# A change to a kernel

A Trainium2 kernel in raw Bass. Each change is traced through the code before it is run; then its result is given, and at the end why.

## The inputs

From the reference program:

~~~python
D_MODEL = 1024
BATCH = 1
SEQ = 256
DEPTH = 2
CHUNK = 64
SB_BLOCK = 128
EPS = 1e-6
GLA_HEADS = 4
GLA_HEAD_K = 64
GLA_HEAD_V = 128
GLA_DK = GLA_HEADS * GLA_HEAD_K
GLA_DV = GLA_HEADS * GLA_HEAD_V
GLA_GATE_RANK = 16
GLA_GATE_NORMALIZER = 16.0
SB_HEADS = 8
SB_HEAD_DIM = 64
SB_D = SB_HEADS * SB_HEAD_DIM
MIX_WIDTH = GLA_DV + SB_D
IN_WIDTH = 2 * GLA_DK + 2 * GLA_DV + GLA_GATE_RANK + 3 * SB_D
CONV_WIDTH = 31
D_FF = -(-8 * D_MODEL // (3 * 256)) * 256
N_EVEN = (DEPTH + 1) // 2
N_ODD = DEPTH // 2
DEPTH_2 = 1
GRID_W = 64
CTX_LEN = 256
MLA_HEADS = 4
MLA_Q_LORA = 256
MLA_KV_LORA = 128
MLA_NOPE = 128
MLA_ROPE = 64
MLA_V = 128
MLA_WIDTH = MLA_HEADS * MLA_V
ROPE_BASE = 10000.0
ATTN_BLOCK = 128
HG_HEADS = 4
HG_K = 128
HG_V = 64
HG_WIDTH = HG_HEADS * HG_V
HG_CHUNK = 64
FN_GROUPS = 4
FN_GROUP_DIM = 64
FN_WIDTH = FN_GROUPS * FN_GROUP_DIM
MIX_WIDTH_2 = MLA_WIDTH + HG_WIDTH + FN_WIDTH
FFN_HIDDEN = -(-8 * D_MODEL // (3 * 256)) * 256
O_CQ = 0
def setup_inputs(seed=0):
    out = dict(first_inputs(seed))
    for name, value in second_inputs(seed + 1).items():
        if name != "x":
            out[name + "_2"] = value
    return out
def setup_inputs(seed=0):
    import zlib
    import numpy as np
    out = dict(_drawn_inputs(seed))
    spreads = {}
    factors = {'hy_sb_q_norm': 4.834,
     'hy_sb_k_norm': 5.265,
     'cv_b_pw1': 5.537,
     'cv_b_dw': 2.832,
     'cv_ln_b': 5.964,
     'cv_b_pw2': 3.645,
     'ctx_2': 3.852,
     'b_mod_2': 2.721,
     'norm1_g_2': 8.0,
     'norm2_g_2': 16.706,
     'q_norm_g_2': 8.0,
     'kv_norm_g_2': 8.0,
     'hg_norm_g_2': 8.0}
    for name, (base, spread) in spreads.items():
        noise = np.random.default_rng([zlib.crc32(name.encode()), seed]).standard_normal(out[name].shape)
        drawn = base * np.exp(spread * noise) if base else spread * noise
        out[name] = __import__('jax').numpy.asarray(drawn.astype(out[name].dtype))
    for name, factor in factors.items():
        out[name] = (out[name] * factor).astype(out[name].dtype)
    return out
~~~

## The kernel

This version passes the check below. Parts that the changes do not touch are left out, as marked.

~~~python
from contextlib import ExitStack
import numpy as np
P = 128
D, T, KT = 1024, 256, 8
FT = 22
BLK = 16
UNIT = BLK * P
SLOTS, RAW_SLOTS = 3, 2
CHUNK = 64
TAPS = 31
EPS = 1e-6
N_IN1, N_OUT, N_PW1, N_IN2 = 12, 4, 8, 11
N_FFN = 33
MODB = 48
# ... lines 15 to 17 left out
U_FFN = [U_OUT1 + N_OUT, 0, 0]
U_PW1 = U_FFN[0] + N_FFN
U_PW2 = U_PW1 + N_PW1
# ... lines 21 to 34 left out
CST = {"ones": (0, 128), "blk": (128, 128), "ident": (256, 128)}
# ... lines 36 to 46 left out
def program(nc, A):
# ... lines 48 to 51 left out
    with ExitStack() as ctx:
        sems = {}
        def S(name):
            if name not in sems:
                sems[name] = ctx.enter_context(nc.semaphore(name))
            return sems[name]
        base = -(-nc.sbuf_base // 64) * 64
        def at(name, kib, cols, dt=F32, parts=P):
            return nc.alloc_sbuf_tensor_at(name, [parts, cols], dt, offset=base + int(kib * 1024))
        raw = at("raw", 0, RAW_SLOTS * UNIT)[:, :].rearrange("p (s n) -> p s n", s=RAW_SLOTS)
        w_hi = at("w_hi", 16, SLOTS * UNIT, F32R)[:, :].rearrange("p (s n) -> p s n", s=SLOTS)
        w_lo = at("w_lo", 40, SLOTS * UNIT, F32R)[:, :].rearrange("p (s n) -> p s n", s=SLOTS)
# ... lines 64 to 67 left out
        HN = at("HN", 112, KT * T)[:, :].rearrange("p (k t) -> p k t", k=KT)
# ... lines 69 to 78 left out
        cst2 = at("cst2", 190, N_CS2)[:, :]
# ... lines 80 to 82 left out
        def prm(name, i=0, n=1):
            return par[:, PAR[name][0] + i:PAR[name][0] + i + n]
        ones, blk, ident = (cst[:, CST[n][0]:CST[n][0] + 128] for n in ("ones", "blk", "ident"))
        def c2(name):
            return cst2[:, CS2[name][0]:CS2[name][0] + CS2[name][1]]
        PS = ctx.enter_context(nc.psum_tensor("PS", [P, 8, 512], F32))[:, :, :]
        def banks(a, b):
            return PS[:, a:b, :].rearrange("p b n -> p (b n)")
        PROJ = at("PROJ", 156, N_IN1 * 512)[:, :].rearrange("p (u n) -> p u n", u=N_IN1)
        QKN = at("QKN", 180, 4 * 512)[:, :]
# ... lines 93 to 115 stand in the diff
        CTX = at("CTX", 168, KT * T)[:, :].rearrange("p (k t) -> p k t", k=KT)
        MU = at("MU", 176, T)[:, :]
        ZF = at("ZF", 156, 4096)[:, :].rearrange("p (d s h t) -> p d s h t", d=2, s=2, h=4)
# ... lines 119 to 134 left out
        MXS = at("MXS", 130, 32)[:, :]
# ... lines 136 to 165 left out
        def split_hi(act, u, slot, rslot, n):
            act.wait_ge(S(f"raw_loaded{rslot}"), n * 16)
            if not (isinstance(u, int) and u < SLOTS):
                act.wait_ge(S("unit_done"), u - (SLOTS - 1))
            nc.scalar.activation(w_hi[:, slot, :], raw[:, rslot, :], ACT.Copy).then_inc(S("hi_done"), 1)
        def split_lo(dve, u, slot, rslot):
            dve.wait_ge(S("hi_done"), u + 1)
            dve.tensor_tensor(w_lo[:, slot, :], raw[:, rslot, :], w_hi[:, slot, :].bitcast(F32),
                              ALU.subtract).then_inc(S("lo_done"), 1)
        def hi(act, u):
            if u < UNITS:
                split_hi(act, u, u % SLOTS, u % RAW_SLOTS, u // RAW_SLOTS + 1)
        def lo(dve, u):
            if u < UNITS:
                split_lo(dve, u, u % SLOTS, u % RAW_SLOTS)
# ... lines 181 to 186 left out
        def feature_unit(slot, outs, src, wait_k=None):
            for nb in range(2):
                for k in range(KT):
                    if nb == 0 and wait_k is not None:
                        wait_k(k)
                    H, L = wblk(slot, nb * KT + k)
                    last = split_mm(outs[nb], H, L, a_hi[:, k, src, :], a_lo[:, k, src, :], k == 0, k == KT - 1)
            return last
        def token_unit(slot, outs):
            for s, t, out in outs:
                for k in range(KT):
                    wh, wl = (w[:, slot, k * 256:(k + 1) * 256] for w in (w_hi, w_lo))
                    xh, xl = (a[:, k, s, t * P:(t + 1) * P] for a in (a_hi, a_lo))
                    nc.tensor.matmul(out, xh, wh, start=k == 0, stop=False)
                    nc.tensor.matmul(out, xl, wh, start=False, stop=False)
                    last = nc.tensor.matmul(out, xh, wl, start=False, stop=k == KT - 1)
            return last
# ... lines 204 to 287 left out
        def out_units_pe(pe, u0, event, update):
            for j in range(N_OUT):
# ... lines 290 to 293 left out
                outs = [PS[:, 4 + j % 2, nb * T:(nb + 1) * T] for nb in range(2)]
# ... lines 295 to 297 left out
        def ffn_pe(pe, f, event):
            u0 = U_FFN[f]
# ... lines 300 to 303 left out
            def gate_up(u, slot, fb, j, first=False):
# ... lines 305 to 307 left out
                outs = [PS[:, 4 + fb, g * T:(g + 1) * T] for g in range(2)]
                feature_unit(slot, outs, 0, (lambda k: wait_act(pe, event, k)) if first else None)\
                    .then_inc(S("unit_done"), 1)
            def down(u, slot, j, par_):
                pe.wait_ge(S("lo_done"), u + 1)
                for kk in range(2):
                    pe.wait_ge(S("h_lo_done"), (j + f * PAIRS) * 2 + kk + 1)
                    for nb in range(KT):
                        H, L = wblk(slot, kk * KT + nb)
# ... lines 317 to 331 left out
        def ffn_act(act, f):
            u0 = U_FFN[f]
# ... lines 334 to 355 left out
        def ffn_dve(dve, f, gate=None):
            u0 = U_FFN[f]
# ... lines 358 to 382 left out
            dve.wait_ge(S("unit_done"), u0 + N_FFN)
            for j in range(4):
                if gate is None:
                    ks = slice(2 * j, 2 * j + 2)
                    dve.tensor_tensor(X[:, ks, :], X[:, ks, :], PS[:, j, :].rearrange("p (k t) -> p k t", k=2),
                                      ALU.add).then_inc(S("x_updated"), 1)
                else:
                    for e in range(2):
                        k = 2 * j + e
# ... lines 392 to 400 stand in the diff
        @block.sync
        def _(sp):
            sp.dma_start(X.rearrange("p k t -> p (k t)"), A["xT"]).then_inc(S("x_loaded"), 16)
            for u in range(RAW_SLOTS):
                sp.dma_start(raw[:, u, :], raw_ap(u)).then_inc(S(f"raw_loaded{u}"), 16)
            with sp.Fori(0, UNITS // RAW_SLOTS - 1) as i:
                for s in range(RAW_SLOTS):
                    sp.wait_ge(S("lo_done"), i * RAW_SLOTS + (s + 1))
                    sp.dma_start(raw[:, s, :], raw_ap(i * RAW_SLOTS + (RAW_SLOTS + s)))\
                        .then_inc(S(f"raw_loaded{s}"), 16)
            sp.wait_ge(S("norm_hn"), 64)
            sp.dma_start(A["out"], HN.rearrange("p k t -> p (k t)")).then_inc(S("out_stored"), 16)
            sp.wait_ge(S("out_stored"), 16)
        @block.tensor
        def _(pe):
            def mod_blocks(a, b):
                for m in range(a, b):
                    pe.wait_ge(S(f"mod_loaded{m % 2}"), 16 * (m // 2 + 1))
                    if m == 0:
                        pe.wait_ge(S("csl_done"), 1)
                    for k in range(KT):
                        i = nc.tensor.matmul(PS[:, 7, 2 * m:2 * m + 2], modraw[:, m % 2, k * P:(k + 1) * P],
# ... lines 423 to 429 stand in the diff
                pe.wait_ge(S("norm_hn"), k + 1)
# ... lines 431 to 470 stand in the diff
                    i = nc.tensor.matmul(
                        PS[half(h % 2), n % 2, ((n // 2) * 2 + h // 2) * P:((n // 2) * 2 + h // 2 + 1) * P],
                        KTOK[r, (n // 2) * T + h * 64:(n // 2) * T + h * 64 + 64],
# ... lines 474 to 479 stand in the diff
                    i = nc.tensor.matmul(PS[:, 2 + h % 2, (h // 2) * T + n * 64:(h // 2) * T + n * 64 + 64],
                                         ST[half(h % 2), n, h // 2, :],
# ... lines 482 to 535 stand in the diff
                if j >= 2:
                    pe.wait_ge(S("cu_done"), j - 1)
# ... lines 538 to 552 stand in the diff
            norm_pe(pe, 4)
            norm_pe(pe, 5)
            pe.wait_ge(S("x_updated"), 16)
            for j in range(5):
                u = U_IN2 + j
                pe.wait_ge(S("lo_done"), u + 1)
                if j >= 2:
                    pe.wait_ge(S("in2_read"), j - 1)
                if j == 0:
                    pe.wait_ge(S("act_lo"), ACT_LO["mix2"] + 4)
                b = 2 * (j % 2)
                feature_unit(u % SLOTS, [PS[:, b + nb, :].rearrange("p (s t) -> p s t", s=2) for nb in range(2)],
                             slice(0, 2)).then_inc(S("unit_done"), 1)
            pe.wait_ge(S("lo_done"), U_IN2 + 6)
# ... lines 567 to 726 left out
            nc.tensor.matmul(PS[:, 3, :], blk, SQO, start=True, stop=True).then_inc(S("hg_oss"), 1)
# ... lines 728 to 731 left out
        @block.scalar
        def _(act):
# ... lines 734 to 741 stand in the diff
            for u in range(3):
# ... lines 743 to 756 stand in the diff
                                         bias=prm("bgate", a))
            i.then_inc(S("gate_read"), 1)
            act.wait_ge(S("gate_read"), 1)
# ... lines 760 to 807 stand in the diff
                    act.wait_ge(S("sb_o"), 4)
                else:
                    act.wait_ge(S("sb_o_read"), 2 * (j - 1))
# ... lines 811 to 819 stand in the diff
                if j >= 2:
# ... lines 821 to 826 stand in the diff
            for j in range(2):
                act.wait_ge(S("ln_d"), j + 1)
                nc.scalar.activation(SQ[:, 4 * j:4 * j + 4, :], HN[:, 4 * j:4 * j + 4, :], ACT.Square)\
                    .then_inc(S("ln_sq"), 1)
            act.wait_ge(S("ln_ss"), 1)
            nc.scalar.activation(RS, PS[:, 6, T:2 * T], ACT.Ln, scale=1.0 / D, bias=prm_eps).then_inc(S("ln_a"), 1)
            act.wait_ge(S("ln_a"), 1)
            nc.scalar.activation(RS, RS, ACT.Exp, scale=-0.5).then_inc(S("ln_a"), 1)
# ... lines 835 to 897 left out
            scale = 192 ** -0.5
            def ml_exp(i):
# ... lines 900 to 904 left out
                nc.scalar.activation(PR[:, i % 2, :], PS[:, (1, 3)[i % 2], :], ACT.Exp, scale=scale,
                                     bias=MXS[:, i:i + 1], accum_out=MXS[:, 8 + i:9 + i]).then_inc(S("ml_exp"), 1)
# ... lines 907 to 957 left out
            nc.scalar.activation(RSO, PS[:, 3, :], ACT.Ln, scale=1.0 / 64, bias=prm_eps).then_inc(S("hg_r"), 1)
            act.wait_ge(S("hg_r"), 2)
            nc.scalar.activation(RSO, RSO, ACT.Exp, scale=-0.5).then_inc(S("hg_r"), 1)
# ... lines 961 to 964 left out
            for j in range(N_OUT):
                hi(act, U_OUT2 + j + 2)
            norm_act(act, 6, lambda k: MOD[:, 24 + k, 0:1], after=SILU)
            ffn_act(act, 2)
            norm_act(act, 7, split=False, before=LN_EXP)
        @block.vector
# ... lines 971 to 995 stand in the diff
                dve.tensor_scalar(LA[:, a * T:(a + 1) * T], PS[:, 3, a * T:(a + 1) * T], prm("bgate", a), 0.0,
                                  ALU.add, ALU.min).then_inc(S("gate_read"), 1)
            dve.wait_ge(S("gate_read"), 3)
# ... lines 999 to 1004 stand in the diff
            dve.tensor_tensor(KEND.rearrange("p (m c) -> p m c", c=CHUNK),
# ... lines 1006 to 1019 stand in the diff
                for a in range(2):
                    U = PS[:, n % 2, ((n // 2) * 2 + a) * P:((n // 2) * 2 + a + 1) * P]
                    if n == 0:
                        dve.tensor_copy(ST[:, 0, a, :], U).then_inc(S("state_done"), 1)
                    else:
# ... lines 1025 to 1038 stand in the diff
            rg = RSG.rearrange("p (a e t) -> p a e t", a=2, e=2)
# ... lines 1040 to 1068 stand in the diff
            def plain(j):
                ks = slice(2 * j, 2 * j + 2)
                dve.tensor_tensor(X[:, ks, :], X[:, ks, :], PS[:, 4 + j % 2, :].rearrange("p (k t) -> p k t", k=2),
                                  ALU.add).then_inc(S("x_updated"), 1)
            residual_units(U_OUT1, plain)
            norm_dve(dve, 1, lambda k: prm("ffnn0", k))
            ffn_dve(dve, 0)
# ... lines 1076 to 1099 stand in the diff
                dve.tensor_tensor(HN[:, ks, :], HN[:, ks, :], MU.unsqueeze(1).to_broadcast([P, 4, T]), ALU.subtract)\
                    .then_inc(S("ln_d"), 1)
            dve.wait_ge(S("ln_a"), 2)
            for k in range(KT):
                dve.scalar_tensor_tensor(HN[:, k, :], HN[:, k, :], prm("lng", k), RS, ALU.mult, ALU.mult)\
                    .then_inc(S("ln_n"), 1)
            for j in range(4):
                ks = slice(2 * j, 2 * j + 2)
                dve.wait_ge(S("cv_hi"), j + 1)
                dve.tensor_tensor(a_lo[:, ks, 0, :], SQ[:, ks, :], a_hi[:, ks, 0, :].bitcast(F32), ALU.subtract)\
                    .then_inc(S("act_lo"), 1)
# ... lines 1111 to 1298 left out
            for a in range(2):
                dve.scalar_tensor_tensor(OH[:, a * T:(a + 1) * T], OH[:, a * T:(a + 1) * T], prm("hgg", a),
                                         RSO[:, a * T:(a + 1) * T], ALU.mult, ALU.mult).then_inc(S("hg_f"), 1)
            dve.wait_ge(S("hg_f"), 5)
            dve.tensor_tensor(MIX[:, 4:6, :].rearrange("p k t -> p (k t)"), OH, ZG, ALU.mult).then_inc(S("hg_out"), 1)
            mix_split_dve(dve, 1)
            def gated(j):
                for e in range(2):
                    k = 2 * j + e
                    i = dve.scalar_tensor_tensor(X[:, k, :], PS[:, 4 + j % 2, e * T:(e + 1) * T], MOD[:, 16 + k, 0:1],
                                                 X[:, k, :], ALU.mult, ALU.add)
# ... lines 1310 to 1312 left out
            ffn_dve(dve, 2, lambda k: MOD[:, 40 + k, 0:1])
            norm_dve(dve, 7, lambda k: prm("fing", k), split=False)
        @block.gpsimd
# ... lines 1316 to 1328 stand in the diff
    return a.reshape(k // P, P, n // P, P).transpose(2, 0, 1, 3)
def _feature_units(blocks):
    b = np.stack(blocks)
    return b.reshape(-1, BLK, P, P).transpose(0, 2, 1, 3).reshape(-1, P, UNIT)
def _token_units(w):
    return w.reshape(KT, P, -1, 256).transpose(2, 1, 0, 3).reshape(-1, P, UNIT)
def _ffn_units(wg, wu, wd):
    g, u = _tiles(wg), _tiles(wu)
    d = wd.reshape(FT, P, KT, P).transpose(0, 2, 1, 3)
# ... lines 1338 to 1345 left out
def _constants():
    ones = np.ones((P, P), np.float32)
    blk = np.kron(np.eye(2, dtype=np.float32), np.ones((64, 64), np.float32))
    cst = np.concatenate([ones, blk, np.eye(P, dtype=np.float32)], 1)
    i = np.arange(P)
    after = (i[:, None] > i[None, :]).astype(np.float32)
    before = (i[:, None] < i[None, :]).astype(np.float32)
# ... lines 1353 to 1359 left out
    masks.append(np.eye(P, dtype=bool))
# ... lines 1361 to 1381 left out
def _lay_out(v):
# ... lines 1383 to 1394 left out
    cq, ckv, kr, hq, hff, hfb, hi, hg, fn = (w2[:, a:b] for a, b in zip(c[:-1], c[1:]))
# ... lines 1396 to 1426 left out
def kernel(**inputs):
# ... lines 1428 to 1432 left out
    A = {k: nc.dram_tensor(k, a.shape, mybir.dt.float32, kind="ExternalInput").ap() for k, a in arrays.items()}
    A["out"] = nc.dram_tensor("out", (P, KT * T), mybir.dt.float32, kind="ExternalOutput").ap()
# ... lines 1435 to 1438 left out
~~~

## The check

Each version is built for the chip and then run in the instruction-level simulator with its race detector on. The run must end, and the outputs must be finite and agree with the reference within bounds. A version can fail by a data race, a semaphore race, a deadlock, NaN or inf, wrong values, a read of memory that it has not written, or a refusal by the build. The simulator fills memory that was never written with NaN and refuses most reads of bytes that still belong to an earlier tile.

## Change 1, to the kernel above

~~~diff
--- before.py
+++ after.py
@@ -93,23 +93,26 @@
         csb = at("csb", 188, N_CSB)[:, :]
         tri, sbmask = csb[:, 0:128], csb[:, 128:512]
         GLR = at("GLR", 131, T, F32, 16)[:, :]
-        LA = at("LA", 73, 512)[:, :]
-        GE = at("GE", 75, 512)[:, :]
-        CUM = at("CUM", 77, 512)[:, :]
         RESET = at("RESET", 120, 512)[:, :]
-        KEND = at("KEND", 81, 512)[:, :]
-        KTOK = at("KTOK", 83, 512)[:, :]
-        DEC = at("DEC", 85, 8)[:, :]
-        ST = at("ST", 86, 1024)[:, :].rearrange("p (n a v) -> p n a v", n=4, a=2)
-        OG = at("OG", 90, 1024)[:, :]
-        OR = at("OR", 94, 1024)[:, :]
-        RSG = at("RSG", 98, 1024)[:, :]
+        LA = at("LA", 122, 512)[:, :]
+        GE = at("GE", 124, 512)[:, :]
+        CUM = at("CUM", 126, 512)[:, :]
+        KEND = at("KEND", 128, 512)[:, :]
+        KTOK = at("KTOK", 190, 512)[:, :]
+        DEC = at("DEC", 192, 8)[:, :]
+        ST = at("ST", 193, 1024)[:, :].rearrange("p (n a v) -> p n a v", n=4, a=2)
+        OG = at("OG", 198, 1024)[:, :]
+        OR = at("OR", 202, 1024)[:, :]
+        RSG = at("RSG", 152, 1024)[:, :]
         SQF = at("SQF", 104, 2048)[:, :]
         RSF = at("RSF", 112, 2048)[:, :]
-        SBL = at("SBL", 120, 768)[:, :].rearrange("p (e n) -> p e n", e=2)
-        SBK = at("SBK", 123, 768)[:, :].rearrange("p (e n) -> p e n", e=2)
-        SBM = at("SBM", 126, 768)[:, :].rearrange("p (e n) -> p e n", e=2)
-        SBZ = at("SBZ", 129, 768)[:, :].rearrange("p (e n) -> p e n", e=2)
+        SBZ = at("SBZ", 104, 3 * 768)[:, :].rearrange("p (g e n) -> p g e n", g=3, e=2)
+        SBL = at("SBL", 114, 2 * 768)[:, :].rearrange("p (g e n) -> p g e n", g=2, e=2)
+        SBK = at("SBK", 121, 768)[:, :].rearrange("p (e n) -> p e n", e=2)
+        SBM = at("SBM", 125, 2 * 768)[:, :].rearrange("p (g e n) -> p g e n", g=2, e=2)
+        PE_TILES = (5, 6, 7)
+        RING = 24
+        DG = at("DG", 120, RING * P)[:, :].rearrange("p (n m) -> p n m", n=RING)
         PADT = T + 32
         CU = at("CU", 156, KT * PADT)[:, :].rearrange("p (k t) -> p k t", k=KT)
         SIG = at("SIG", 166, 2 * T)[:, :].rearrange("p (f t) -> p f t", f=2)
@@ -392,9 +395,11 @@
                         i = dve.scalar_tensor_tensor(X[:, k, :], PS[:, j, e * T:(e + 1) * T], gate(k), X[:, k, :],
                                                      ALU.mult, ALU.add)
                     i.then_inc(S("x_updated"), 1)
-        tick = at("tick", 207.125, 8)[:, :]
         epsc = at("epsc", 207.1875, 2)[:, :]
         prm_eps = epsc[:, 0:1]
+        QK_BANK = (6, 6, 4, 5)
+        TAP_GAP = 12
+        MOD_EARLY = 28
         def half(e):
             return slice(64 * e, 64 * e + 64)
         block = ctx.enter_context(nc.Block())
@@ -423,7 +428,7 @@
                                              CSL[:, k, :], start=k == 0, stop=k == KT - 1)
                     i.then_inc(S("mod_done"), 1)
             pe.wait_ge(S("cst_loaded"), 16)
-            pe.wait_ge(S("memset_done"), 4)
+            pe.wait_ge(S("memset_done"), 3)
             norm_pe(pe, 0)
             pe.wait_ge(S("par_loaded"), 16)
             for k in range(KT):
@@ -431,40 +436,46 @@
                 i = nc.tensor.matmul(PS[0:16, 3, 0:T], par[:, PAR["wglr"][0] + 16 * k:PAR["wglr"][0] + 16 * k + 16],
                                      HN[:, k, :], start=k == 0, stop=k == KT - 1)
             i.then_inc(S("glr_mm"), 1)
-            with pe.Fori(0, 2) as i:
-                for q in range(6):
-                    pe.wait_ge(S("lo_done"), i * 6 + (q + 1))
-                    pe.wait_ge(S(f"bank{4 + q % 2}_free"), i * 3 + (q // 2 + 1))
-                    if q == 0:
-                        pe.wait_ge(S("act_lo"), 4)
-                    b = 4 + q % 2
-                    outs = [PS[:, b, t * T:(t + 1) * T] for t in range(2)]
-                    if q < 2:
-                        last = token_unit(q % SLOTS, [(0, t, outs[t]) for t in range(2)])
-                    else:
-                        last = feature_unit(q % SLOTS, outs, 0)
-                    last.then_inc(S("unit_done"), 1)
+            def in1(u):
+                pe.wait_ge(S("lo_done"), u + 1)
+                if u == 0:
+                    pe.wait_ge(S("act_lo"), 4)
+                if u >= 2:
+                    pe.wait_ge(S(f"proj{u % 2}_copied"), u // 2)
+                outs = [PS[:, 4 + u % 2, t * T:(t + 1) * T] for t in range(2)]
+                if u in (0, 1, 6, 7):
+                    last = token_unit(u % SLOTS, [(0, t, outs[t]) for t in range(2)])
+                else:
+                    last = feature_unit(u % SLOTS, outs, 0)
+                last.then_inc(S("unit_done"), 1)
+            def qk_ss(j):
+                pe.wait_ge(S("qk_sq"), j + 1)
+                if j == 0:
+                    pe.wait_ge(S("norm_rs"), 1)
+                if j == 1:
+                    pe.wait_ge(S("qk_rs"), 1)
+                if j >= 2:
+                    pe.wait_ge(S(f"proj{j % 2}_copied"), 6)
+                nc.tensor.matmul(PS[:, QK_BANK[j], :], blk, SQF[:, j * 512:(j + 1) * 512], start=True, stop=True)\
+                    .then_inc(S("qk_ss"), 1)
+            for u in range(6):
+                in1(u)
             pe.wait_ge(S("glr_done"), 1)
             for a in range(2):
                 i = nc.tensor.matmul(PS[:, 3, a * T:(a + 1) * T],
                                      par[0:16, PAR["wgate2"][0] + a * P:PAR["wgate2"][0] + (a + 1) * P],
                                      GLR, start=True, stop=True)
             i.then_inc(S("gate_mm"), 1)
-            for j in range(4):
-                pe.wait_ge(S("qk_sq"), j + 1)
-                if j == 3:
-                    pe.wait_ge(S("gate_read"), 3)
-                i = nc.tensor.matmul(PS[:, j, :], blk, SQF[:, j * 512:(j + 1) * 512], start=True, stop=True)
-                i.then_inc(S("qk_ss"), 1)
-            mod_blocks(0, 8)
+            in1(6)
+            in1(7)
             pe.wait_ge(S("kend_done"), 1)
             for t in range(2):
                 for a in range(2):
-                    i = nc.tensor.transpose(PS[:, 4, (t * 2 + a) * P:(t * 2 + a + 1) * P],
+                    i = nc.tensor.transpose(PS[:, 2, (t * 2 + a) * P:(t * 2 + a + 1) * P],
                                             KEND[:, a * T + t * P:a * T + (t + 1) * P], ident)
             i.then_inc(S("ktok_mm"), 1)
+            in1(8)
             pe.wait_ge(S("ktok_done"), 1)
-            pe.wait_ge(S("qk_rs"), 1)
             for n in range(4):
                 for h in range(4):
                     r = half(n % 2)
@@ -474,6 +485,8 @@
                         PROJ[r, h // 2, (n // 2) * T + (h % 2) * P:(n // 2) * T + (h % 2 + 1) * P],
                         start=True, stop=True)
             i.then_inc(S("upd_mm"), 1)
+            in1(9)
+            pe.wait_ge(S("gate_read"), 3)
             for n in range(4):
                 pe.wait_ge(S("state_done"), 2 * n + 2)
                 for h in range(4):
@@ -482,54 +495,71 @@
                                          PROJ[half(h % 2), 3, (h // 2) * T + n * 64:(h // 2) * T + n * 64 + 64],
                                          start=True, stop=True)
             i.then_inc(S("og_mm"), 1)
+            qk_ss(0)
+            in1(10)
             pe.wait_ge(S("og_sq"), 1)
             for e in range(2):
                 i = nc.tensor.matmul(PS[:, e, :], ones, OR[:, e * 512:(e + 1) * 512], start=True, stop=True)
             i.then_inc(S("og_ss"), 1)
+            qk_ss(1)
+            in1(11)
+            qk_ss(2)
+            qk_ss(3)
             def sb_z(g):
                 if g == 0:
-                    pe.wait_ge(S("qkn_done"), 2)
-                    pe.wait_ge(S("og_rs"), 2)
+                    pe.wait_ge(S("qkn_done"), 3)
+                    pe.wait_ge(S("og_rs"), 1)
+                if g == 1:
+                    pe.wait_ge(S("og_done"), 1)
+                if g == 2:
+                    pe.wait_ge(S("qkn_done"), 4)
                 if g >= 2:
-                    pe.wait_ge(S("sb_lz2"), g - 1)
+                    pe.wait_ge(S("sb_v"), 3 * g - 3)
                 for e in range(2):
                     r, b = half(e), 2 * (g % 2) + e
                     kT, qT = QKN[r, g * T:(g + 1) * T], QKN[r, 1024 + g * T:1024 + (g + 1) * T]
                     nc.tensor.matmul(PS[:, b, 0:256], kT[:, 0:P], qT, start=True, stop=True)
                     i = nc.tensor.matmul(PS[:, b, 256:384], kT[:, P:T], qT[:, P:T], start=True, stop=True)
                 i.then_inc(S("sb_z"), 1)
-            sb_z(0)
-            for g in range(4):
-                if g < 3:
-                    sb_z(g + 1)
+            def sb_between(g):
                 pe.wait_ge(S("sb_keep"), g + 1)
                 if g == 0:
-                    pe.wait_ge(S("bank5_free"), 7)
-                    pe.wait_ge(S("ktok_done"), 1)
+                    pe.wait_ge(S("qk_rs"), 7)
                 else:
                     pe.wait_ge(S("sb_lz2"), g)
                 for e in range(2):
-                    nc.tensor.matmul(PS[:, 4 + e, 0:384], tri, SBM[:, e, :], start=True, stop=False)
-                    i = nc.tensor.matmul(PS[:, 4 + e, 128:256], ones, SBM[:, e, 256:384], start=False, stop=True)
+                    nc.tensor.matmul(PS[:, 4 + e, 0:384], tri, SBM[:, g % 2, e, :], start=True, stop=False)
+                    i = nc.tensor.matmul(PS[:, 4 + e, 128:256], ones, SBM[:, g % 2, e, 256:384],
+                                         start=False, stop=True)
                 i.then_inc(S("sb_between"), 1)
+            def sb_out(g):
                 pe.wait_ge(S("sb_w"), g + 1)
                 if g:
                     pe.wait_ge(S("sb_o_read"), g)
-                else:
-                    pe.wait_ge(S("norm_rs"), 1)
                 for e in range(2):
                     hcol = (g * 2 + e) * 64
                     v = [PROJ[:, 6 + hcol // 256, t * T + hcol % 256:t * T + hcol % 256 + 64] for t in range(2)]
-                    nc.tensor.matmul(PS[half(e), 6, 0:256], v[0], SBZ[:, e, 0:256], start=True, stop=False)
-                    i = nc.tensor.matmul(PS[half(e), 6, 128:256], v[1], SBZ[:, e, 256:384], start=False, stop=True)
+                    nc.tensor.matmul(PS[half(e), 6, 0:256], v[0], SBZ[:, g % 3, e, 0:256], start=True, stop=False)
+                    i = nc.tensor.matmul(PS[half(e), 6, 128:256], v[1], SBZ[:, g % 3, e, 256:384],
+                                         start=False, stop=True)
                 i.then_inc(S("sb_o"), 1)
+            sb_z(0)
+            sb_z(1)
+            for g in range(6):
+                if g < 4:
+                    sb_between(g)
+                mod_blocks(4 * g, 4 * g + 4)
+                if g < 2:
+                    sb_z(g + 2)
+                if 1 <= g < 5:
+                    sb_out(g - 1)
             pe.wait_ge(S("sb_lz2"), 4)
             out_units_pe(pe, U_OUT1, "o1", 0)
             norm_pe(pe, 1)
-            mod_blocks(8, 12)
+            mod_blocks(24, 26)
             ffn_pe(pe, 0, "ffn0")
             norm_pe(pe, 2)
-            mod_blocks(12, 16)
+            mod_blocks(26, MOD_EARLY)
             for j in range(N_PW1):
                 u = U_PW1 + j
                 pe.wait_ge(S("lo_done"), u + 1)
@@ -538,15 +568,26 @@
                 outs = [PS[:, 4 + j % 2, g * T:(g + 1) * T] for g in range(2)]
                 feature_unit(u % SLOTS, outs, 0, (lambda k: wait_act(pe, "mix1", k)) if j == 0 else None)\
                     .then_inc(S("unit_done"), 1)
-                mod_blocks(16 + 4 * j, 20 + 4 * j)
+            for i_, k in enumerate(PE_TILES):
+                pe.wait_ge(S("cu_done"), k + 1)
+                for j in range(TAPS):
+                    n = i_ * TAPS + j
+                    pe.wait_ge(S("diag_built"), n + 1)
+                    nc.tensor.matmul(PS[:, i_, 0:T], DG[:, n % RING, :], CU[:, k, j:j + T], start=j == 0,
+                                     stop=j == TAPS - 1).then_inc(S("diag_used"), 1)
             for k in range(KT):
-                pe.wait_ge(S("cv_done"), k + 1)
+                if k in PE_TILES:
+                    pe.wait_ge(S("cv_pe_done"), PE_TILES.index(k) + 1)
+                elif k in (0, 2):
+                    pe.wait_ge(S("tap_done"), (2 if k == 0 else 5) * TAPS)
                 i = nc.tensor.matmul(PS[:, 6, 0:T], ones, HN[:, k, :], start=k == 0, stop=k == KT - 1)
             i.then_inc(S("ln_sum"), 1)
+            mod_blocks(MOD_EARLY, MOD_EARLY + 4)
             for k in range(KT):
                 pe.wait_ge(S("ln_sq"), k // 4 + 1)
                 i = nc.tensor.matmul(PS[:, 6, T:2 * T], ones, SQ[:, k, :], start=k == 0, stop=k == KT - 1)
             i.then_inc(S("ln_ss"), 1)
+            mod_blocks(MOD_EARLY + 4, MODB)
             out_units_pe(pe, U_PW2, "cv", 2)
             norm_pe(pe, 3)
             ffn_pe(pe, 1, "ffn1")
@@ -734,8 +775,7 @@
             act.dma_start(par, A["par"]).then_inc(S("par_loaded"), 16)
             act.dma_start(cst, A["cst"]).then_inc(S("cst_loaded"), 16)
             act.dma_start(csb, A["csb"]).then_inc(S("csb_loaded"), 16)
-            act.dma_start(cst2, A["cst2"]).then_inc(S("cst2_loaded"), 16)
-            act.wait_ge(S("memset_done"), 4)
+            act.wait_ge(S("memset_done"), 3)
             act.wait_ge(S("par_loaded"), 16)
             nc.scalar.activation(CSL.rearrange("p k c -> p (k c)"), prm("c2", 0, 16), ACT.Silu).then_inc(S("csl_done"), 1)
             norm_act(act, 0, before=LN_EXP)
@@ -743,14 +783,24 @@
                 hi(act, u)
             act.wait_ge(S("glr_mm"), 1)
             nc.scalar.activation(GLR, PS[0:16, 3, 0:T], ACT.Copy).then_inc(S("glr_done"), 1)
-            with act.Fori(0, 2) as i:
-                for q in range(6):
-                    if q % 2 == 0:
-                        act.wait_ge(S("unit_done"), i * 6 + (q + 1))
-                        nc.scalar.activation(PROJ[:, bass.ds(i * 6 + q, 1), :].rearrange("p a n -> p (a n)"),
-                                             PS[:, 4, :], ACT.Copy).then_inc(S("bank4_free"), 1)
-                    w = q + 3
-                    split_hi(act, i * 6 + w, w % SLOTS, w % RAW_SLOTS, i * 3 + (w // RAW_SLOTS + 1))
+            def copy_proj(u):
+                act.wait_ge(S("unit_done"), u + 1)
+                nc.scalar.activation(PROJ[:, u, :], PS[:, 4, :], ACT.Copy).then_inc(S("proj0_copied"), 1)
+            def qk_square(j):
+                act.wait_ge(S(f"proj{j % 2}_copied"), (8 + j) // 2 + 1)
+                nc.scalar.activation(SQF[:, j * 512:(j + 1) * 512], PROJ[:, 8 + j, :], ACT.Square)\
+                    .then_inc(S("qk_sq"), 1)
+            def qk_rstd(j):
+                r = RSF[:, j * 512:(j + 1) * 512]
+                act.wait_ge(S("qk_ss"), j + 1)
+                nc.scalar.activation(r, PS[:, QK_BANK[j], :], ACT.Ln, scale=1.0 / 64, bias=prm_eps)\
+                    .then_inc(S("qk_rs"), 1)
+                act.wait_ge(S("qk_rs"), 2 * j + 1)
+                nc.scalar.activation(r, r, ACT.Exp, scale=-0.5).then_inc(S("qk_rs"), 1)
+            for u in range(6):
+                if u % 2 == 0:
+                    copy_proj(u)
+                hi(act, u + 3)
             act.wait_ge(S("gate_mm"), 1)
             for a in range(2):
                 i = nc.scalar.activation(GE[:, a * T:(a + 1) * T], PS[:, 3, a * T:(a + 1) * T], ACT.Abs,
@@ -760,48 +810,67 @@
             nc.scalar.activation(GE, GE, ACT.Exp, scale=-1.0).then_inc(S("gate_act"), 1)
             act.wait_ge(S("gate_act"), 1)
             nc.scalar.activation(GE, GE, ACT.Ln, bias=1.0).then_inc(S("gate_act"), 1)
-            for j in range(4):
-                if j == 0:
-                    act.wait_ge(S("bank4_free"), 7)
-                    act.wait_ge(S("bank5_free"), 7)
-                nc.scalar.activation(SQF[:, j * 512:(j + 1) * 512], PROJ[:, 8 + j, :], ACT.Square)\
-                    .then_inc(S("qk_sq"), 1)
             act.wait_ge(S("gla_diff"), 1)
             nc.scalar.activation(KEND, KEND, ACT.Exp, scale=1.0 / 16).then_inc(S("gla_exp"), 1)
             nc.scalar.activation(DEC, CUM.rearrange("p (m c) -> p m c", c=CHUNK)[:, :, CHUNK - 1], ACT.Exp,
                                  scale=1.0 / 16).then_inc(S("gla_exp"), 1)
-            act.wait_ge(S("qk_ss"), 4)
-            nc.scalar.activation(RSF, banks(0, 4), ACT.Ln, scale=1.0 / 64, bias=prm_eps).then_inc(S("qk_rs"), 1)
-            act.wait_ge(S("qk_rs"), 1)
-            nc.scalar.activation(RSF, RSF, ACT.Exp, scale=-0.5).then_inc(S("qk_rs"), 1)
-            act.wait_ge(S("ktok_mm"), 1)
-            nc.scalar.activation(KTOK, PS[:, 4, :], ACT.Copy).then_inc(S("ktok_done"), 1)
+            copy_proj(6)
+            hi(act, 9)
+            act.wait_ge(S("proj1_copied"), 3)
             nc.scalar.activation(RSG, PROJ[:, 4:6, :].rearrange("p a n -> p (a n)"), ACT.Exp, scale=-1.0)\
                 .then_inc(S("r_exp"), 1)
+            hi(act, 10)
+            act.wait_ge(S("ktok_mm"), 1)
+            nc.scalar.activation(KTOK, PS[:, 2, :], ACT.Copy).then_inc(S("ktok_done"), 1)
+            copy_proj(8)
+            qk_square(0)
+            hi(act, 11)
+            hi(act, 12)
+            qk_square(1)
             act.wait_ge(S("og_mm"), 1)
             nc.scalar.activation(OG, banks(2, 4), ACT.Copy, scale=CHUNK ** -0.5).then_inc(S("og_done"), 1)
             act.wait_ge(S("og_done"), 1)
             nc.scalar.activation(OR, OG, ACT.Square).then_inc(S("og_sq"), 1)
+            qk_rstd(0)
+            copy_proj(10)
+            qk_square(2)
+            hi(act, 13)
             act.wait_ge(S("og_ss"), 1)
             nc.scalar.activation(OR, banks(0, 2), ACT.Ln, scale=1.0 / P, bias=prm_eps).then_inc(S("og_rs"), 1)
             act.wait_ge(S("og_rs"), 1)
             nc.scalar.activation(OR, OR, ACT.Exp, scale=-0.5).then_inc(S("og_rs"), 1)
-            def zps(g):
-                b = 2 * (g % 2)
-                return PS[:, b:b + 2, 0:384]
-            for g in range(4):
+            qk_rstd(1)
+            qk_square(3)
+            qk_rstd(2)
+            qk_rstd(3)
+            def sb_log(g):
+                l = SBL[:, g % 2]
                 act.wait_ge(S("sb_z"), g + 1)
-                if g:
-                    act.wait_ge(S("sb_keep"), g)
-                nc.scalar.activation(SBL, zps(g), ACT.Abs, scale=0.125).then_inc(S("sb_a"), 1)
+                if g >= 2:
+                    act.wait_ge(S("sb_keep"), g - 1)
+                nc.scalar.activation(l, PS[:, 2 * (g % 2):2 * (g % 2) + 2, 0:384], ACT.Abs, scale=0.125)\
+                    .then_inc(S("sb_a"), 1)
                 act.wait_ge(S("sb_a"), 3 * g + 1)
-                nc.scalar.activation(SBL, SBL, ACT.Exp, scale=-1.0).then_inc(S("sb_a"), 1)
+                nc.scalar.activation(l, l, ACT.Exp, scale=-1.0).then_inc(S("sb_a"), 1)
                 act.wait_ge(S("sb_a"), 3 * g + 2)
-                nc.scalar.activation(SBL, SBL, ACT.Ln, bias=1.0).then_inc(S("sb_a"), 1)
+                nc.scalar.activation(l, l, ACT.Ln, bias=1.0).then_inc(S("sb_a"), 1)
+            def sb_weights(g):
                 act.wait_ge(S("sb_lz2"), g + 1)
-                nc.scalar.activation(SBZ, SBZ, ACT.Exp).then_inc(S("sb_exp"), 1)
+                nc.scalar.activation(SBZ[:, g % 3], SBZ[:, g % 3], ACT.Exp).then_inc(S("sb_exp"), 1)
+            def sb_store(g):
                 act.wait_ge(S("sb_o"), g + 1)
                 nc.scalar.activation(MIX[:, 4 + g, :], PS[:, 6, 0:T], ACT.Copy).then_inc(S("sb_o_read"), 1)
+            act.wait_ge(S("qkn_done"), 4)
+            act.wait_ge(S("gla_out"), 1)
+            for g in range(6):
+                if g < 4:
+                    sb_log(g)
+                if 1 <= g < 5:
+                    sb_weights(g - 1)
+                if g == 1:
+                    hi(act, 14)
+                if g >= 2:
+                    sb_store(g - 2)
             def mix1_ready(act, j):
                 if j < 2:
                     act.wait_ge(S("gla_out"), 1)
@@ -811,9 +880,16 @@
             mix_split_act(act, 0, mix1_ready)
             for j in range(1, N_OUT):
                 hi(act, U_OUT1 + j + 2)
+            act.dma_start(cst2, A["cst2"]).then_inc(S("cst2_loaded"), 16)
             norm_act(act, 1, after=SILU)
             ffn_act(act, 0)
             norm_act(act, 2, before=LN_EXP, after=SIGMOID)
+            def diagonal(n):
+                k, j = PE_TILES[n // TAPS], n % TAPS
+                if n >= RING:
+                    act.wait_ge(S("diag_used"), n - RING + 1)
+                nc.scalar.activation(DG[:, n % RING, :], ident, ACT.Copy, scale=prm("wdw", k * TAPS + j))\
+                    .then_inc(S("diag_built"), 1)
             for j in range(N_PW1):
                 hi(act, U_PW1 + j + 2)
                 act.wait_ge(S("unit_done"), U_PW1 + j + 1)
@@ -821,6 +897,18 @@
                     act.wait_ge(S("cu_done"), j - 1)
                 nc.scalar.activation(SIG[:, j % 2, :], PS[:, 4 + j % 2, T:2 * T], ACT.Sigmoid,
                                      bias=prm("bpw1", 8 + j)).then_inc(S("sig_done"), 1)
+                for n in range(RING // N_PW1 * j, RING // N_PW1 * (j + 1)):
+                    diagonal(n)
+            i_ = 0
+            for n in range(RING, RING + len(PE_TILES) * TAPS):
+                if n < len(PE_TILES) * TAPS:
+                    diagonal(n)
+                if n - RING + 1 == TAPS * (i_ + 1):
+                    act.wait_ge(S("diag_used"), TAPS * (i_ + 1))
+                    k = PE_TILES[i_]
+                    nc.scalar.activation(HN[:, k, :], PS[:, i_, 0:T], ACT.Identity, bias=prm("bdw", k))\
+                        .then_inc(S("cv_pe_done"), 1)
+                    i_ += 1
             table(LN_EXP)
             act.wait_ge(S("ln_sum"), 1)
             nc.scalar.activation(MU, PS[:, 6, 0:T], ACT.Copy, scale=1.0 / D).then_inc(S("ln_mu"), 1)
@@ -971,25 +1059,25 @@
         def _(dve):
             dve.memset(zero, 0.0).then_inc(S("memset_done"), 1)
             dve.memset(epsc, EPS).then_inc(S("memset_done"), 1)
-            dve.memset(tick, 0.0).then_inc(S("memset_done"), 1)
             dve.memset(RESET, 1.0).then_inc(S("memset_done"), 1)
-            dve.wait_ge(S("memset_done"), 4)
+            dve.wait_ge(S("memset_done"), 3)
             dve.memset(RESET.rearrange("p (m c) -> p m c", c=CHUNK)[:, :, 0:1], 0.0).then_inc(S("memset_done"), 1)
-            dve.wait_ge(S("memset_done"), 5)
-            dve.memset(tick[:, 1:2], 0.0).then_inc(S("bank4_free"), 1)
-            dve.memset(tick[:, 0:1], 0.0).then_inc(S("bank5_free"), 1)
             dve.wait_ge(S("par_loaded"), 16)
             norm_dve(dve, 0, lambda k: prm("mixn0", k))
             for u in range(3):
                 lo(dve, u)
-            with dve.Fori(0, 2) as i:
-                for q in range(6):
-                    if q % 2 == 1:
-                        dve.wait_ge(S("unit_done"), i * 6 + (q + 1))
-                        dve.tensor_copy(PROJ[:, bass.ds(i * 6 + q, 1), :].rearrange("p a n -> p (a n)"),
-                                        PS[:, 5, :]).then_inc(S("bank5_free"), 1)
-                    w = q + 3
-                    split_lo(dve, i * 6 + w, w % SLOTS, w % RAW_SLOTS)
+            def copy_proj(u):
+                dve.wait_ge(S("unit_done"), u + 1)
+                dve.tensor_copy(PROJ[:, u, :], PS[:, 5, :]).then_inc(S("proj1_copied"), 1)
+            def qk_norm(j):
+                dve.wait_ge(S("qk_rs"), 2 * j + 2)
+                dve.scalar_tensor_tensor(QKN[:, j * 512:(j + 1) * 512], PROJ[:, 8 + j, :],
+                                         prm(("sbk", "sbq")[j // 2]), RSF[:, j * 512:(j + 1) * 512], ALU.mult,
+                                         ALU.mult).then_inc(S("qkn_done"), 1)
+            for u in range(6):
+                if u % 2 == 1:
+                    copy_proj(u)
+                lo(dve, u + 3)
             dve.wait_ge(S("gate_mm"), 1)
             dve.wait_ge(S("gate_read"), 1)
             for a in range(2):
@@ -999,6 +1087,7 @@
             dve.wait_ge(S("gate_act"), 2)
             dve.tensor_tensor(LA, LA, GE, ALU.subtract).then_inc(S("gla_dve"), 1)
             dve.wait_ge(S("gla_dve"), 1)
+            dve.wait_ge(S("memset_done"), 4)
             dve.tensor_tensor_scan(CUM, RESET, LA, 0.0, ALU.mult, ALU.add).then_inc(S("gla_dve"), 1)
             dve.wait_ge(S("gla_dve"), 2)
             cum = CUM.rearrange("p (m c) -> p m c", c=CHUNK)
@@ -1006,14 +1095,17 @@
                               cum[:, :, CHUNK - 1:CHUNK].to_broadcast([P, 8, CHUNK]), cum, ALU.subtract)\
                 .then_inc(S("gla_diff"), 1)
             dve.wait_ge(S("gla_exp"), 1)
-            dve.wait_ge(S("bank4_free"), 7)
+            dve.wait_ge(S("proj0_copied"), 2)
             dve.tensor_tensor(KEND, KEND, PROJ[:, 2, :], ALU.mult).then_inc(S("kend_done"), 1)
-            dve.wait_ge(S("qk_rs"), 2)
-            for j, g in enumerate(("sbk", "sbq")):
-                dve.scalar_tensor_tensor(QKN[:, j * 1024:(j + 1) * 1024],
-                                         PROJ[:, 8 + 2 * j:10 + 2 * j, :].rearrange("p a n -> p (a n)"), prm(g),
-                                         RSF[:, j * 1024:(j + 1) * 1024], ALU.mult, ALU.mult)\
-                    .then_inc(S("qkn_done"), 1)
+            lo(dve, 9)
+            copy_proj(7)
+            lo(dve, 10)
+            dve.wait_ge(S("r_exp"), 1)
+            dve.tensor_scalar(RSG, RSG, 1.0, None, ALU.add).then_inc(S("r_dve"), 1)
+            dve.wait_ge(S("r_dve"), 1)
+            dve.reciprocal(RSG, RSG).then_inc(S("r_dve"), 1)
+            dve.wait_ge(S("r_dve"), 2)
+            dve.tensor_tensor(RSG, RSG, PROJ[:, 4:6, :].rearrange("p a n -> p (a n)"), ALU.mult).then_inc(S("r_dve"), 1)
             dve.wait_ge(S("upd_mm"), 1)
             dve.wait_ge(S("gla_exp"), 2)
             for n in range(4):
@@ -1025,14 +1117,15 @@
                         dve.wait_ge(S("state_done"), 2 * n + a - 1)
                         dve.scalar_tensor_tensor(ST[:, n, a, :], ST[:, n - 1, a, :], DEC[:, a * 4 + n:a * 4 + n + 1], U,
                                                  ALU.mult, ALU.add).then_inc(S("state_done"), 1)
-            dve.wait_ge(S("r_exp"), 1)
-            dve.tensor_scalar(RSG, RSG, 1.0, None, ALU.add).then_inc(S("r_dve"), 1)
-            dve.wait_ge(S("r_dve"), 1)
-            dve.reciprocal(RSG, RSG).then_inc(S("r_dve"), 1)
-            dve.wait_ge(S("r_dve"), 2)
-            dve.tensor_tensor(RSG, RSG, PROJ[:, 4:6, :].rearrange("p a n -> p (a n)"), ALU.mult).then_inc(S("r_dve"), 1)
+            lo(dve, 11)
+            copy_proj(9)
+            lo(dve, 12)
+            qk_norm(0)
+            lo(dve, 13)
             dve.wait_ge(S("og_rs"), 2)
             dve.scalar_tensor_tensor(OG, OG, prm("glan"), OR, ALU.mult, ALU.mult).then_inc(S("r_dve"), 1)
+            qk_norm(1)
+            copy_proj(11)
             dve.wait_ge(S("r_dve"), 4)
             og = OG.rearrange("p (e a t) -> p a e t", e=2, a=2)
             mx = MIX[:, 0:4, :].rearrange("p (a e) t -> p a e t", a=2)
@@ -1040,29 +1133,50 @@
             for a in range(2):
                 i = dve.tensor_tensor(mx[:, a], og[:, a], rg[:, a], ALU.mult)
             i.then_inc(S("gla_out"), 1)
+            qk_norm(2)
+            qk_norm(3)
             dve.wait_ge(S("csb_loaded"), 16)
             mb = sbmask.unsqueeze(1).to_broadcast([P, 2, 384])
-            for g in range(4):
-                b = 2 * (g % 2)
-                z = PS[:, b:b + 2, 0:384]
+            def sb_keep(g):
+                z = PS[:, 2 * (g % 2):2 * (g % 2) + 2, 0:384]
                 dve.wait_ge(S("sb_a"), 3 * g + 3)
+                if g:
+                    dve.wait_ge(S("sb_v"), 3 * g)
+                    dve.wait_ge(S("sb_keep"), g)
                 dve.tensor_scalar(SBK, z, 0.125, 0.0, ALU.mult, ALU.max).then_inc(S("sb_v"), 1)
                 dve.wait_ge(S("sb_v"), 3 * g + 1)
-                dve.scalar_tensor_tensor(SBK, SBK, -1.0, SBL, ALU.mult, ALU.subtract).then_inc(S("sb_v"), 1)
+                dve.scalar_tensor_tensor(SBK, SBK, -1.0, SBL[:, g % 2], ALU.mult, ALU.subtract).then_inc(S("sb_v"), 1)
                 dve.wait_ge(S("sb_v"), 3 * g + 2)
-                if g:
-                    dve.wait_ge(S("sb_o"), g)
-                dve.tensor_tensor(SBM, SBK, mb, ALU.mult).then_inc(S("sb_keep"), 1)
-                dve.scalar_tensor_tensor(SBZ, z, 0.125, SBK, ALU.mult, ALU.add).then_inc(S("sb_v"), 1)
+                if g >= 2:
+                    dve.wait_ge(S("sb_between"), g - 1)
+                dve.tensor_tensor(SBM[:, g % 2], SBK, mb, ALU.mult).then_inc(S("sb_keep"), 1)
+                if g == 3:
+                    dve.wait_ge(S("sb_o"), 1)
+                dve.scalar_tensor_tensor(SBZ[:, g % 3], z, 0.125, SBK, ALU.mult, ALU.add).then_inc(S("sb_v"), 1)
+            def sb_add(g):
                 dve.wait_ge(S("sb_v"), 3 * g + 3)
                 dve.wait_ge(S("sb_between"), g + 1)
-                dve.tensor_tensor(SBZ, SBZ, PS[:, 4:6, 0:384], ALU.add).then_inc(S("sb_lz2"), 1)
+                dve.tensor_tensor(SBZ[:, g % 3], SBZ[:, g % 3], PS[:, 4:6, 0:384], ALU.add).then_inc(S("sb_lz2"), 1)
+            def sb_mask(g):
+                w = SBZ[:, g % 3].rearrange("p e (b n) -> p e b n", b=3)[:, :, 0:3:2, :]
+                m = sbmask.rearrange("p (b n) -> p b n", b=3)[:, 0:3:2, :].unsqueeze(1).to_broadcast([P, 2, 2, P])
                 dve.wait_ge(S("sb_exp"), g + 1)
-                dve.tensor_tensor(SBZ, SBZ, mb, ALU.mult).then_inc(S("sb_w"), 1)
+                dve.tensor_tensor(w, w, m, ALU.mult).then_inc(S("sb_w"), 1)
+            for g in range(6):
+                if g < 4:
+                    sb_keep(g)
+                if g == 1:
+                    lo(dve, 14)
+                if g >= 2:
+                    sb_mask(g - 2)
+                if 1 <= g < 5:
+                    sb_add(g - 1)
             mix_split_dve(dve, 0)
             def residual_units(u0, add):
                 for j in range(N_OUT):
                     if not (u0 == U_OUT1 and j == 0):
+                        if u0 == U_PW2 and j == 0:
+                            dve.wait_ge(S("lo_done"), u0 + 2)
                         lo(dve, u0 + j + 2)
                     dve.wait_ge(S("unit_done"), u0 + j + 1)
                     add(j)
@@ -1076,24 +1190,31 @@
             norm_dve(dve, 2, lambda k: prm("mixn1", k))
             dve.memset(CU[:, :, 0:TAPS - 1], 0.0).then_inc(S("cu_zero"), 1)
             dve.wait_ge(S("cu_zero"), 1)
-            for p in range(KT // 2):
-                for k in (2 * p, 2 * p + 1):
-                    lo(dve, U_PW1 + k + 2)
-                    dve.wait_ge(S("sig_done"), k + 1)
-                    dve.scalar_tensor_tensor(CU[:, k, TAPS - 1:TAPS - 1 + T], PS[:, 4 + k % 2, 0:T], prm("bpw1", k),
-                                             SIG[:, k % 2, :], ALU.add, ALU.mult).then_inc(S("cu_done"), 1)
+            def gate(k):
+                dve.wait_ge(S("sig_done"), k + 1)
+                dve.scalar_tensor_tensor(CU[:, k, TAPS - 1:TAPS - 1 + T], PS[:, 4 + k % 2, 0:T], prm("bpw1", k),
+                                         SIG[:, k % 2, :], ALU.add, ALU.mult).then_inc(S("cu_done"), 1)
+            n, gated_ = 0, 0
+            for group in ((0, 1), (2, 3, 4)):
+                while gated_ <= group[-1]:
+                    gate(gated_)
+                    gated_ += 1
+                dve.wait_ge(S("cu_done"), group[-1] + 1)
                 for j in range(TAPS):
-                    for k in (2 * p, 2 * p + 1):
-                        n = 2 * TAPS * p + 2 * j + k % 2
+                    for k in group:
                         u, w = CU[:, k, j:j + T], prm("wdw", k * TAPS + j)
                         if j == 0:
-                            dve.wait_ge(S("cu_done"), k + 1)
                             dve.tensor_scalar(HN[:, k, :], u, w, prm("bdw", k), ALU.mult, ALU.add)\
                                 .then_inc(S("tap_done"), 1)
                         else:
-                            dve.wait_ge(S("tap_done"), n - 1 - 2 * p)
+                            dve.wait_ge(S("tap_done"), n - len(group) + 1)
                             i = dve.scalar_tensor_tensor(HN[:, k, :], u, w, HN[:, k, :], ALU.mult, ALU.add)
-                            i.then_inc(S("tap_done") if j < TAPS - 1 else S("cv_done"), 1)
+                            i.then_inc(S("tap_done"), 1)
+                        n += 1
+                        if n % TAP_GAP == 0 and gated_ < KT:
+                            gate(gated_)
+                            gated_ += 1
+            dve.wait_ge(S("tap_done"), (KT - len(PE_TILES)) * TAPS)
             dve.wait_ge(S("ln_mu"), 1)
             for j in range(2):
                 ks = slice(4 * j, 4 * j + 4)
@@ -1316,13 +1437,22 @@
         def _(pool):
             for m in range(2):
                 pool.dma_start(modraw[:, m, :], A["wmod"][m]).then_inc(S(f"mod_loaded{m}"), 16)
-            with pool.Fori(0, MODB // 2 - 1) as i:
+            def load_mod(i):
                 for m in range(2):
                     pool.wait_ge(S("mod_done"), i * 2 + (m + 1))
                     pool.dma_start(modraw[:, m, :], A["wmod"][bass.ds(i * 2 + (2 + m), 1)].rearrange("a p n -> (a p) n"))\
                         .then_inc(S(f"mod_loaded{m}"), 16)
+            with pool.Fori(0, MOD_EARLY // 2) as i:
+                load_mod(i)
             pool.wait_ge(S("x_updated"), 4)
             pool.dma_start(CTX.rearrange("p k t -> p (k t)"), A["ctxT"]).then_inc(S("ctx_loaded"), 16)
+            for u in range(U_PW1 + 2, U_PW1 + N_PW1 + 2):
+                pool.wait_ge(S("hi_done"), u + 1)
+                pool.wait_ge(S("lo_done"), u)
+                pool.tensor_tensor(w_lo[:, u % SLOTS, :], raw[:, u % RAW_SLOTS, :], w_hi[:, u % SLOTS, :].bitcast(F32),
+                                   ALU.subtract).then_inc(S("lo_done"), 1)
+            with pool.Fori(MOD_EARLY // 2, MODB // 2 - 1) as i:
+                load_mod(i)
     print("semaphores", len(sems))
 def _tiles(a):
     k, n = a.shape
~~~

### Trace

1. Hunks in order.
 - Buffers: LA, GE, CUM, KEND go to 122-130 KiB. KTOK, DEC, ST, OG, OR go to 190-206, and RSG to 152. SBZ gets three slots at 104, SBL two at 114, SBM two at 125. SBK is at 121, and DG is a new ring at 120.
 - `tick` goes; QK_BANK, TAP_GAP and MOD_EARLY arrive.
 - PE: `memset_done` 3. The `in1` calls are unrolled and mixed with the GLA and qk work on banks 0-6. `sb_z`, `sb_between` and `sb_out` are pipelined with `mod_blocks`. Convolution tiles 5, 6, 7 run as matmuls on banks 0-2.
 - ACT: cst2 load later, `copy_proj`, `qk_square`, `qk_rstd`, `sb_log`, `sb_weights`, `sb_store`, `hi(act, 14)`, `diagonal`.
 - DVE: `copy_proj`, `qk_norm`, `sb_keep`, `sb_add`, `sb_mask`, `lo(dve, 14)`, regrouped taps.
 - Pool: two ranges of `load_mod`, with eight `lo` subtractions between them.

2. Memsets. DVE makes three increments (zero, epsc, RESET), waits for 3, then makes the fourth. PE and ACT wait for 3. The scan that reads RESET now has `dve.wait_ge(S("memset_done"), 4)`. These counts agree.

3. Do the projection banks keep their order? `in1(2)` waits proj0_copied 1, `in1(3)` proj1_copied 1, `in1(6)` proj0_copied 3, and `in1(11)` proj1_copied 5. Even units are copied by ACT and odd ones by DVE, once each, so each wait covers the last reader of its bank. RSG's Exp reads PROJ 4, an ACT result. ACT's `copy_proj(6)` waited for unit_done 7, and `in1(6)` had waited for the copy of unit 4, so that read is ordered.

4. Does the front end make progress? ACT does hi 3 to 8 in its loop; hi(8) needs unit_done 6, which `in1(5)` gives. After the gate work come copy 6, hi 9, hi 10 (unit_done 8), KTOK, copy 8, hi 11 (9), hi 12 (10) and hi 13 (11). DVE does lo 9, copy 7, lo 10, states, lo 11, copy 9, lo 12, qk_norm(0), lo 13. `qk_square(1)` needs proj1_copied 5, the copy of unit 9, which DVE reaches after lo 11, and hi(11) precedes it on ACT. lo 13 needs hi_done 14, and ACT reaches hi(13) without waiting for anything that DVE does after lo 13. This stretch runs.

5. PSUM in the middle. KTOK's transposes use bank 2 and ktok_done covers their reader. The `og` matmuls use banks 2 and 3 after `pe.wait_ge(S("gate_read"), 3)`. `qk_ss(0)` and `qk_ss(1)` share bank 6 behind norm_rs 1 and qk_rs 1, and the last two follow the sixth copies of banks 4 and 5. `sb_between(0)` waits qk_rs 7, the Ln that reads bank 5. All are covered by semaphores.

6. QKN. `sb_z(0)` and `sb_z(1)` read K tile 0 and Q tile 2, ready at qkn_done 3. Groups 2 and 3 need qkn_done 4, which g == 2 waits for. The overlays of SBZ on SQF/RSF and of SBL on RSF come after `qk_norm(3)`: SBL by `act.wait_ge(S("qkn_done"), 4)`, and SBZ by the `sb_a` wait in `sb_keep`, since ACT makes those increments only behind that `qkn_done` wait.

7. The attention pipeline, trip 0. PE issues z0 and z1. ACT does `sb_log(0)`, giving sb_a 3. DVE does `sb_keep(0)`, giving sb_keep 1 and sb_v 3. PE does `sb_between(0)`, giving sb_between 1, then mod blocks 0-3 and z2.

8. Trip 1 on ACT, in program order: `sb_log(1)`; then `sb_weights(0)`, which begins `act.wait_ge(S("sb_lz2"), g + 1)`, so sb_lz2 >= 1; then `hi(act, 14)`. On DVE: `sb_keep(1)`; then `lo(dve, 14)`; then, as g is 1, no mask; then `sb_add(0)`, which alone makes the first `sb_lz2` increment. Can `lo(dve, 14)` pass before `hi(act, 14)`? `split_lo` opens with `dve.wait_ge(S("hi_done"), u + 1)`, which is hi_done >= 15.

9. Count hi_done at that point. Units 0-2 give 3, units 3-8 bring it to 9, and units 9, 10, 11, 12, 13 bring it to 14. The fifteenth increment is `hi(act, 14)` itself, since the next call, `hi(act, U_OUT1 + j + 2)` with j = 1, is unit 15 and later on ACT. The guard `if u < UNITS` does not drop unit 14, because it belongs to the out-projection at U_OUT1 = 12, the unit right after the 12 of N_IN1.

10. So DVE waits for hi_done 15. ACT can give that only after it passes sb_lz2 >= 1, and DVE can give that only after it passes hi_done 15. Each wait stands ahead of the other's producer in an in-order stream, so no timing frees it. In the old loop ACT had issued hi up to unit 14 before attention, and DVE its lo, so the cycle is new. PE stops too: `sb_between(1)` waits sb_lz2 1. Pool stops in `load_mod`, and SP with no further lo_done.

11. Remaining places. Pool's `load_mod` 0 to 13 loads blocks 2-29 and needs mod_done up to 28, which PE produces before PW1. Pool's subtractions cover U_PW1+2 to U_PW1+9, matching ACT's hi calls, and DVE waits lo_done U_PW2+2 before resuming, so the lo_done increments stay ordered. DG is 24 x 512 bytes, 12 KiB, from 120 to 132. `diagonal(n)` waits diag_used n-23 before it reuses a slot. The taps wait `n - len(group) + 1`, which is the previous tap of the same tile. Nothing here comes before the stall.

12. The other tenants of 152 KiB and 190-206 KiB sit in omitted lines and are not judged. No illegal operand is seen: Pool touches only SBUF, and the `sb_mask` patterns have three free dimensions on both sides.

13. Weighing. The ring between ACT and DVE in trip 1 is certain on every schedule, and its waits and calls stand on printed lines. Nothing found earlier in the run fails. The expected result is that the version never ends, stuck with ACT on sb_lz2 and DVE on hi_done. A race at an unseen address overlap is the only rival.

Verdict before the run: it deadlocks (chance of passing: 2 in 100).

### Result

The version deadlocked.

~~~text
DeadlockException: Deadlock detected!
simulate(): machine quiescent with 42 timeline(s) still parked — deadlock:
  core 0 I-5426: parked on SemWait { wait: SyncWait { sync_type: semaphore, id: 142, ant_name: Some("sb_lz2"), wait_mode: sem_ge_imm, wait_value: Some(1), wait_reg: None }, receive_overhead_ns: 8 }
  core 0 I-6692: parked on SemWait { wait: SyncWait { sync_type: semaphore, id: 198, ant_name: Some("hi_done"), wait_mode: sem_ge_imm, wait_value: Some(15), wait_reg: None }, receive_overhead_ns: 7 }
  core 0 I-8072: parked on SemWait { wait: SyncWait { sync_type: semaphore, id: 103, ant_name: Some("lo_done"), wait_mode: sem_ge_reg, wait_value: None, wait_reg: Some("SP_tmp_151") }, receive_overhead_ns: 0 }
  core 0 I-8113: parked on SemWait { wait: SyncWait { sync_type: semaphore, id: 139, ant_name: Some("mod_done"), wait_mode: sem_ge_reg, wait_value: None, wait_reg: Some("Pool_tmp_7982") }, receive_overhead_ns: 8 }
  core 0 I-933: parked on SemWait { wait: SyncWait { sync_type: semaphore, id: 142, ant_name: Some("sb_lz2"), wait_mode: sem_ge_imm, wait_value: Some(1), wait_reg: None }, receive_overhead_ns: 29 }
[cut]
~~~

## Trying a fix

Step 10 found it: the waits `sb_lz2` 1 and `hi_done` 15 are ACT's `sb_weights(0)` and DVE's `lo(dve, 14)`. Placing `hi(act, 14)` ahead of `sb_weights` breaks the ring on ACT, whose inputs for unit 14 are ready, and leaves DVE's order alone.

~~~diff
--- before.py
+++ after.py
@@ -866,8 +866,8 @@
                 if g < 4:
                     sb_log(g)
+                if g == 1:
+                    hi(act, 14)
                 if 1 <= g < 5:
                     sb_weights(g - 1)
-                if g == 1:
-                    hi(act, 14)
                 if g >= 2:
                     sb_store(g - 2)
~~~

`hi(act, 14)` then needs only unit_done 12, from `in1(11)`, and the eighth load of raw slot 0, which SP issues at lo_done 13. Both precede attention, so DVE can pass `lo(dve, 14)` and reach `sb_add(0)`. Later attention trips close on paper. The main risk is a second fault in the convolution, which the first run never reached, or an address overlap in left-out lines. Chance of passing: 85 in 100.

The patched version passed the check.

The pass confirms that the ring between ACT and DVE was the fault and that neither the convolution nor an overlap hid a second one that the check sees; the patched version was not run on a chip. The patch cures the fault by order alone and adds no wait. It gives up only the place of one call: `sb_weights(0)` now follows the split of unit 14 on ACT. Every other part of the change stays.

## Why change 1 failed

The rule that decides the case comes from the code: each engine's stream meets its waits in order, so two engines can never go on when each one's only producing call stands behind its own wait on the other. The Trainium skill's debugging page lists unsatisfiable waits as a hang cause, so a chip would hang too.

In the kernel before the change the `Fori` loop issued `split_hi` and `split_lo` through unit 14 before attention, which kept both calls clear of the attention waits.

The trace in hindsight. The forecast was right. Steps 8 to 10 decided it, and they hold: the order of the calls in trip 1, the count of 14 against 15, and the closed ring. The stops of SP and Pool came as step 10 said.

Step 9 took U_OUT1 = 12 by inference, since its definition is left out; the message's 15 needs only `u + 1` with u = 14. Step 11 ends falsely: trips 0 and 1 of Pool's `load_mod` run before the stall, and Pool stops in trip 2. Step 12 is false where it puts all the other tenants of 190 to 206 KiB in omitted lines: `cst2` at 190 is printed, and the change moves its load behind ACT's `gla_out` wait. The width of `cst2` and any further tenants are left out. Step 12 left the overlaps there and at 152 KiB unjudged, and step 13 kept an address race as a rival. The pass of the patched version, with the same placements, answers that as far as the detector sees.

To carry over. When a change moves calls within engines' in-order streams, check, in each trip of a loop, that the producing call stands ahead of any wait that can be met, directly or through a third engine, only after the consuming engine has passed its wait on that call.
